# A change to a kernel

A Trainium2 kernel in Tile. Each change is traced through the code before it is run; then its result is given, and at the end why.

## The inputs

From the reference program:

~~~python
D_MODEL = 1024
BATCH = 1
SEQ = 512
DEPTH = 2
N_A = DEPTH // 2
N_B = DEPTH - N_A
CONV_WIDTH = 31
N_HEADS = 8
HEAD_DIM = 64
V_DIM = 2 * HEAD_DIM
QK_WIDTH = 2 * N_HEADS * HEAD_DIM
V_WIDTH = N_HEADS * V_DIM
N_BUCKETS = 32
MAX_DISTANCE = 128
Q_BLOCK = 128
N_EXPERTS = 16
N_GROUPS = 4
EXPERTS_PER_GROUP = N_EXPERTS // N_GROUPS
TOP_K = 2
D_EXPERT = 512
ALPHA = (2.0 * DEPTH) ** 0.25
BETA = (8.0 * DEPTH) ** -0.25
LN_EPS = 1e-5
kernel_name = "yoco_conformer_diffattn_grouped_moe"
_drawn_inputs = setup_inputs
def setup_inputs(seed: int = 0) -> dict:
    key = jax.random.key(seed)
    ks = jax.random.split(key, 32)
    nrm = jax.random.normal
    D, f32 = D_MODEL, jnp.float32
    w_kv_k = nrm(ks[9], (D, QK_WIDTH), f32) * D ** -0.5
    w_kv_v = nrm(ks[10], (D, V_WIDTH), f32) * D ** -0.5 * BETA
    return {
        "x": nrm(ks[0], (BATCH, SEQ, D), f32),
        "a_w_pw1": nrm(ks[1], (N_A, D, 2 * D), f32) * D ** -0.5,
        "a_b_pw1": 0.02 * nrm(ks[2], (N_A, 2 * D), f32),
        "a_w_dw": nrm(ks[3], (N_A, CONV_WIDTH, D), f32) * CONV_WIDTH ** -0.5,
        "a_b_dw": 0.02 * nrm(ks[4], (N_A, D), f32),
        "a_ln_g": 1.0 + 0.02 * nrm(ks[5], (N_A, D), f32),
        "a_ln_b": 0.02 * nrm(ks[6], (N_A, D), f32),
        "a_w_pw2": nrm(ks[7], (N_A, D, D), f32) * D ** -0.5 * BETA,
        "a_b_pw2": 0.02 * nrm(ks[8], (N_A, D), f32),
        "w_kv": jnp.concatenate([w_kv_k, w_kv_v], axis=1),
        "b_w_q": nrm(ks[11], (N_B, D, QK_WIDTH), f32) * D ** -0.5,
        "b_lambda": 0.1 * nrm(ks[12], (N_B, 4, HEAD_DIM), f32),
        "b_subln_g": 1.0 + 0.02 * nrm(ks[13], (N_B, V_DIM), f32),
        "b_w_o": nrm(ks[14], (N_B, V_WIDTH, D), f32) * V_WIDTH ** -0.5 * BETA,
        "rel_bias": 0.5 * nrm(ks[15], (N_BUCKETS, N_HEADS), f32),
        "ln_mix_g": 1.0 + 0.02 * nrm(ks[16], (DEPTH, D), f32),
        "ln_mix_b": 0.02 * nrm(ks[17], (DEPTH, D), f32),
        "ln_ffn_g": 1.0 + 0.02 * nrm(ks[18], (DEPTH, D), f32),
        "ln_ffn_b": 0.02 * nrm(ks[19], (DEPTH, D), f32),
        "router_w": nrm(ks[20], (D, N_EXPERTS), f32) * D ** -0.5,
        "router_bias": 0.01 * nrm(ks[21], (N_EXPERTS,), f32),
        "moe_w_gate": nrm(ks[22], (DEPTH, N_EXPERTS, D, D_EXPERT), f32) * D ** -0.5,
        "moe_w_up": nrm(ks[23], (DEPTH, N_EXPERTS, D, D_EXPERT), f32) * D ** -0.5,
        "moe_w_down": nrm(ks[24], (DEPTH, N_EXPERTS, D_EXPERT, D), f32) * D_EXPERT ** -0.5 * BETA,
    }
def setup_inputs(seed=0):
    import zlib
    import numpy as np
    out = dict(_drawn_inputs(seed))
    spreads = {}
    factors = {'a_b_pw1': 3.638, 'b_subln_g': 4.482}
    for name, (base, spread) in spreads.items():
        noise = np.random.default_rng([zlib.crc32(name.encode()), seed]).standard_normal(out[name].shape)
        drawn = base * np.exp(spread * noise) if base else spread * noise
        out[name] = __import__('jax').numpy.asarray(drawn.astype(out[name].dtype))
    for name, factor in factors.items():
        out[name] = (out[name] * factor).astype(out[name].dtype)
    return out
~~~

## The kernel

This version passes the check below. Parts that the changes do not touch are left out, as marked.

~~~python
import math
from contextlib import ExitStack
import numpy as np
import concourse.bass as bass
import concourse.tile as tile
from concourse import mybir
from concourse._compat import with_exitstack
F32 = mybir.dt.float32
F32R = mybir.dt.float32r
F16 = mybir.dt.float16
I32 = mybir.dt.int32
AF = mybir.ActivationFunctionType
ALU = mybir.AluOpType
AX = mybir.AxisListType
PSUM = bass.MemoryType.PSUM
DRAM = bass.MemoryType.DRAM
P = 128
D = 1024
T = 512
NT = T // P
KC = D // P
TAPS = 31
HEADS = 8
E = 16
NG = 4
F = 512
EPS = 1e-5
ALPHA = 4.0 ** 0.25
LAM0 = 0.8 - 0.6 * math.exp(-0.3 * 1)
BIG = 1.0e30
MAX_EXTRA = 7
RAW = 4
PE_CHUNKS = (5, 6, 7)
C_ID, C_TRI, C_IOTA, C_TID, C_REV, C_EXP, C_T16 = 0, 128, 256, 384, 388, 404, 420
C_W = 676
L_REL = 384
def shape_constants():
# ... lines 38 to 52 left out
    oh = np.zeros((33, L_REL), np.float32)
# ... lines 54 to 61 left out
def trunk(ctx: ExitStack, tc, x, a_w_pw1, a_b_pw1, a_w_dw, a_b_dw, a_ln_g, a_ln_b, a_w_pw2, a_b_pw2,
# ... lines 63 to 66 left out
    V, A, G, S, PE = nc.vector, nc.scalar, nc.gpsimd, nc.sync, nc.tensor
    uid = [0]
    def nm(s):
        uid[0] += 1
        return f"{s}_{uid[0]}"
    cp = ctx.enter_context(tc.tile_pool(name="cp", bufs=1))
# ... lines 73 to 75 left out
    def psum_plan(**tags):
        pst.close()
        p = pst.enter_context(tc.tile_pool(name=nm("ps"), bufs=1, space=PSUM, reuse_waits="tile"))
# ... lines 79 to 81 left out
    dr = ctx.enter_context(tc.tile_pool(name="dr", bufs=1, space=DRAM))
    def pbank(tag, shape):
        p, n = psum[tag]
        return p.tile(shape, F32, tag=tag, name=nm(tag), bufs=n)
    def bank(shape):
        return pbank("mm", shape)
    def tbank(shape):
        return pbank("tp", shape)
    psum_plan(mm=6, tp=2)
    def piece(src, shape):
        raw = ring.tile(shape, F32, tag="raw", name=nm("raw"), bufs=RAW)
        S.dma_start(raw, src)
        hi = ring.tile(shape, F32R, tag="hi", name=nm("hi"))
        lo = ring.tile(shape, F32R, tag="lo", name=nm("lo"))
        A.activation(hi, raw, AF.Copy)
        V.tensor_tensor(lo, raw, hi.bitcast(F32), op=ALU.subtract)
        return hi, lo
    def split(hi, lo, src):
        A.activation(hi, src, AF.Copy)
        V.tensor_tensor(lo, src, hi.bitcast(F32), op=ALU.subtract)
    def dense_pieces(w, c0):
        v = w[:, c0:c0 + 512].rearrange("(h j p) c -> h p j c", h=2, p=P)
        return [piece(v[h], [P, 4, 512]) for h in range(2)]
    def mm3(acc, sh, sl, mh, ml, first, last):
        PE.matmul(acc, sh, mh, start=first, stop=False)
# ... lines 107 to 113 stand in the diff
    cs = cp.tile([P, C_W - P], F32, name="cs")
    G.dma_start(cs, cst[:, P:C_W])
    tid = cs[:, C_TID - P:C_TID - P + NT]
    rev = cs[:, C_REV - P:C_REV - P + E]
    eidx = cs[:, C_EXP - P:C_EXP - P + E]
    mhalf = cp.tile([P, 8], F32, name="mhalf")
    V.memset(mhalf, -0.5)
    ones = cp.tile([P, P], F32, name="ones")
    V.memset(ones, 1.0)
    ones16 = cp.tile([P, P], F16, name="ones16")
    V.memset(ones16, 1.0)
    tri16 = cp.tile([P, P], F16, name="tri16")
# ... lines 126 to 131 stand in the diff
        t = cp.tile([P, 8], F32, tag="rs_t", name=nm("rs_t"), bufs=4)
        if scale is None:
            V.tensor_scalar(t[:, :n], var, EPS, None, op0=ALU.add)
        else:
            V.tensor_scalar(t[:, :n], var, scale, EPS, op0=ALU.mult, op1=ALU.add)
        G.tensor_tensor(dst, t[:, :n], mhalf[:, :n], op=ALU.pow)
    def layer_norm(r, g_bc, b_bc):
        st = cp.tile([P, 2, 6], F32, tag="ln_st", name=nm("ln_st"), bufs=4)
        for h in range(2):
            V.bn_stats(st[:, h], r[:, h * 512:(h + 1) * 512])
        mv = cp.tile([P, 2], F32, tag="ln_mv", name=nm("ln_mv"), bufs=4)
# ... lines 143 to 150 stand in the diff
        return t
    def transpose_tokens(dsts, src, strided):
        v = src.rearrange("t (p j) -> t j p", j=KC) if strided else src.rearrange("t (j p) -> t j p", p=P)
        for h in range(2):
            pt = tbank([P, 4, P])
            for j in range(4):
                PE.transpose(pt[:, j], v[:, 4 * h + j], ident)
# ... lines 158 to 173 stand in the diff
        sel = t4("sel", [P, NT, E])
        V.tensor_tensor(sel, aff, rb[:, None, :].to_broadcast([P, NT, E]), op=ALU.add)
        s5 = sel.rearrange("p t (g a b) -> p (t g) a b", g=NG, a=2)
        mx = t4("gmx", [P, NT * NG, 2])
        mn = t4("gmn", [P, NT * NG, 2])
        V.tensor_tensor(mx, s5[:, :, :, 0], s5[:, :, :, 1], op=ALU.max)
        V.tensor_tensor(mn, s5[:, :, :, 0], s5[:, :, :, 1], op=ALU.min)
# ... lines 181 to 213 stand in the diff
        PE.matmul(pc[:, 0:NT], tri16, msk, start=True, stop=False)
# ... lines 215 to 240 stand in the diff
        for k in (2, 3):
            V.tensor_scalar(nb2, cnt, float(k * P), None, op0=ALU.is_gt)
            V.tensor_tensor(nb, nb, nb2, op=ALU.add)
        nx = t4("nx", [P, 1])
# ... lines 245 to 270 stand in the diff
                                     in_offset=bass.IndirectOffsetOnAxis(ap=ixcol, axis=0),
                                     bounds_check=T - 1, oob_is_err=False)
                return xg
            def transposed(xg):
                xh = mp.tile([P, KC, P], F32R, tag="xgh", name=nm("xgh"))
                xl = mp.tile([P, KC, P], F32R, tag="xgl", name=nm("xgl"))
                transpose_tokens(lambda h, pt: split(xh[:, 4 * h:4 * h + 4], xl[:, 4 * h:4 * h + 4], pt), xg, True)
                return xh, xl
# ... lines 279 to 281 left out
            def halves_out(w):
                v = w.rearrange("(p j) d -> p j d", j=4)
                return [piece(v[:, 2 * h:2 * h + 2], [P, 2, D]) for h in range(2)]
            def project(xh, xl, w):
                acc = bank([P, F])
                for h in range(2):
                    wh, wl = w[h]
                    for j in range(4):
# ... lines 290 to 296 stand in the diff
                A.activation(sg, g, AF.Silu)
                u = project(xh, xl, halves_in(wu))
                hh = mp.tile([P, F], F32, tag="hh", name=nm("hh"))
                V.tensor_tensor(hh, sg, u, op=ALU.mult)
                hT = mp.tile([P, 4, P], F32R, tag="hTh", name=nm("hTh"))
                hL = mp.tile([P, 4, P], F32R, tag="hTl", name=nm("hTl"))
                hv = hh.rearrange("t (p j) -> t j p", j=4)
                pt = tbank([P, 4, P])
                for j in range(4):
                    PE.transpose(pt[:, j], hv[:, j], ident)
                split(hT, hL, pt)
                wdp = halves_out(wd)
                y = mp.tile([P, D], F32, tag="y", name=nm("y"))
                accs = [bank([P, 512]) for _ in range(2)]
                for h in range(2):
                    wh, wl = wdp[h]
                    for n in range(2):
                        c = slice(n * 512, (n + 1) * 512)
                        for j in range(2):
# ... lines 316 to 410 stand in the diff
        xt = [m0.tile([P, D], F32, name=f"xt{b}") for b in range(NT)]
        for b in range(NT):
            S.dma_start(xt[b], x[0, P * b:P * (b + 1)])
        xh = m0.tile([P, KC, T], F32R, tag="Ah", name="xh")
        xl = m0.tile([P, KC, T], F32R, tag="Al", name="xl")
        y = m0.tile([P, KC, T], F32, name="yconv")
# ... lines 417 to 423 stand in the diff
                transpose_tokens(lambda h, pt: split(xh[:, 4 * h:4 * h + 4, tsl], xl[:, 4 * h:4 * h + 4, tsl], pt),
                                 xt[b], False)
            h = ma.tile([P, KC, T + TAPS - 1], F32, name="hglu")
            G.memset(h[:, :, 0:TAPS - 1], 0.0)
            for half in range(2):
                wa = dense_pieces(w1, 512 * half)
                if half == 0:
                    vr = ring.tile([41, P], F32, tag="raw", name="vr", bufs=RAW)
                    A.dma_start(vr[0:16], a_b_pw1[0].rearrange("(c p) -> c p", p=P))
                    A.dma_start(vr[16:24], a_b_dw[0].rearrange("(c p) -> c p", p=P))
                    A.dma_start(vr[24:32], a_ln_g[0].rearrange("(c p) -> c p", p=P))
                    A.dma_start(vr[32:40], a_ln_b[0].rearrange("(c p) -> c p", p=P))
                    A.dma_start(vr[40:41], b_subln_g)
                    wr = ring.tile([TAPS, D], F32, tag="raw", name="wr", bufs=RAW)
                    A.dma_start(wr, a_w_dw[0])
# ... lines 439 to 441 left out
                    for q in range(2):
                        pt = tbank([P, 4, 32])
# ... lines 444 to 447 left out
                accs = []
                for cc in range(4):
                    acc = bank([P, T])
                    for k in range(KC):
                        wh, wl = wa[k // 4]
# ... lines 453 to 455 left out
                wg = dense_pieces(w1, D + 512 * half)
                for cc in range(4):
                    c = 4 * half + cc
                    acc = bank([P, T])
                    for k in range(KC):
                        wh, wl = wg[k // 4]
                        sl = slice(cc * P, (cc + 1) * P)
                        mm3(acc, wh[:, k % 4, sl], wl[:, k % 4, sl], xh[:, k], xl[:, k], k == 0, k == KC - 1)
                    sg = ma.tile([P, T], F32, tag="sig", name=nm("sig"), bufs=1)
# ... lines 465 to 474 left out
            for c in PE_CHUNKS:
# ... lines 476 to 478 left out
                acc = bank([P, T])
# ... lines 480 to 499 left out
        with tc.tile_pool(name="m0b", bufs=1, reuse_waits="tile") as mb:
            w2p = [dense_pieces(w2, 512 * n) for n in range(2)]
            g0 = vec_bc(mb, ln_mix_g[0], "g0")
            b0 = vec_bc(mb, ln_mix_b[0], "b0")
            st = cp.tile([P, NT, 2, 6], F32, name="cst6")
            for hf in range(2):
                for b in range(NT):
                    pt = tbank([P, 4, P])
                    for j in range(4):
                        PE.transpose(pt[:, j], y[:, 4 * hf + j, P * b:P * (b + 1)], ident)
                    V.bn_stats(st[:, b, hf], pt)
            mv = cp.tile([P, NT, 2], F32, name="cmv")
            for b in range(NT):
                V.bn_aggr(mv[:, b], st[:, b])
            rs = cp.tile([P, NT], F32, name="crs")
# ... lines 515 to 550 stand in the diff
            rh = mb.tile([33, L_REL], F32, name="rh")
            A.dma_start(rh, relhot)
            for h in range(HEADS):
                rbc = mb.tile([33, P], F32, tag="rbc", name=nm("rbc"), bufs=2)
                V.tensor_scalar(rbc, ones[0:33], rel[:, h:h + 1], None, op0=ALU.mult)
                pb = tbank([P, L_REL])
                PE.matmul(pb, rbc, rh, start=True, stop=True)
                bb = mb.tile([P, L_REL], F32, tag="bb", name=nm("bb"), bufs=2)
                V.tensor_copy(bb, pb)
                S.dma_start(brel[h], bb)
            lam4 = mb.tile([P, 4, 64], F32, name="lam4")
            A.dma_start(lam4, b_lambda[0][None, :, :].to_broadcast([P, 4, 64]))
            lj = mb.tile([P, 64], F32, name="lj")
            l2 = cp.tile([P, 2], F32, name="l2")
            for i in range(2):
                V.tensor_tensor_reduce(lj, lam4[:, 2 * i], lam4[:, 2 * i + 1], 1.0, 0.0, op0=ALU.mult, op1=ALU.add,
                                       accum_out=l2[:, i:i + 1])
            A.activation(l2, l2, AF.Exp)
            nlam = cp.tile([P, 1], F32, name="nlam")
            V.tensor_tensor(nlam, l2[:, 1:2], l2[:, 0:1], op=ALU.subtract)
            V.tensor_scalar(nlam, nlam, -LAM0, None, op0=ALU.add)
# ... lines 572 to 594 stand in the diff
                tsl = slice(P * b, P * (b + 1))
                acc = bank([P, 512])
                for k in range(KC):
# ... lines 598 to 610 stand in the diff
                for cc in range(4):
                    acc = bank([P, T])
                    sl = slice(cc * P, (cc + 1) * P)
                    for k in range(KC):
                        wh, wl = wa[k // 4]
# ... lines 616 to 621 stand in the diff
        wo = [dense_pieces(b_w_o[0], 512 * n) for n in range(2)]
        lg = cp.tile([P, NT, E], F32, tag="lg", name=nm("lg"))
        psum_plan(sc=2, po=1, tp=2, mm=1)
        row = {}
        def scores(i, h):
            tsl = slice(P * i, P * (i + 1))
            nk = P * (i + 1)
            nbias = min(nk, 2 * P)
            bp = 64 * (h % 2)
            if h == 0:
                row[i] = dict(ob=at.tile([P, HEADS, P], F32, tag="ob", name=nm("ob"), bufs=2),
                              ss=cp.tile([P, HEADS], F32, tag="ss", name=nm("ss"), bufs=2))
            sc = pbank("sc", [P, 2, T])
# ... lines 635 to 654 left out
        def turn(i, h):
            u = row[i, h]
            pt = tbank([P, 4, P])
# ... lines 658 to 681 left out
        def close_row(i):
            tsl = slice(P * i, P * (i + 1))
            xr = at.tile([P, D], F32, tag="xr1", name=nm("xr1"), bufs=1)
# ... lines 685 to 687 left out
            def osplit(h, pt):
                d = slice(4 * h, 4 * h + 4)
                A.activation(oh_[:, d], pt, AF.Copy, scale=sub[:, 0:1])
                V.scalar_tensor_tensor(ol_[:, d], pt, sub[:, 0:1], oh_[:, d].bitcast(F32),
                                       op0=ALU.mult, op1=ALU.subtract)
            transpose_tokens(osplit, row[i]["ob"].rearrange("t h d -> t (h d)"), False)
            yield
            for n in range(2):
                acc = bank([P, 512])
                for k in range(KC):
                    wh, wl = wo[n][k // 4]
                    mm3(acc, oh_[:, k], ol_[:, k], wh[:, k % 4], wl[:, k % 4], k == 0, k == KC - 1)
                c = slice(512 * n, 512 * (n + 1))
                V.scalar_tensor_tensor(xr[:, c], xr[:, c], ALPHA, acc, op0=ALU.mult, op1=ALU.add)
                yield
            layer_norm(xr, g1, b1)
# ... lines 704 to 709 stand in the diff
            if n < len(units):
                scores(*units[n])
            if 0 <= n - 1 < len(units):
                turn(*units[n - 1])
            if n >= 2:
                values(*units[n - 2])
                if todo and next(todo[0], True):
                    todo.pop(0)
                if units[n - 2][1] == HEADS - 1:
                    todo.append(close_row(units[n - 2][0]))
        for gen in todo:
            for _ in gen:
# ... lines 722 to 734 stand in the diff
        "ln_mix_g", "ln_mix_b", "ln_ffn_g", "ln_ffn_b",
        "router_w", "router_bias", "moe_w_gate", "moe_w_up", "moe_w_down"]
def kernel(**inputs):
    import concourse.bacc as bacc
    from concourse.bass_utils import run_bass_kernel_spmd
    nc = bacc.Bacc("TRN2", target_bir_lowering=False, num_devices=1)
    arrays, args = {}, []
    cst, relhot = shape_constants()
    for name in _INS + ["cst", "relhot"]:
        a = np.ascontiguousarray({"cst": cst, "relhot": relhot}[name] if name in ("cst", "relhot") else inputs[name])
        arrays[f"in_{name}"] = a
        args.append(nc.dram_tensor(f"in_{name}", a.shape, mybir.dt.from_np(a.dtype), kind="ExternalInput").ap())
    args.append(nc.dram_tensor("out", (1, T, D), F32, kind="ExternalOutput").ap())
# ... lines 748 to 751 left out
~~~

## The check

Each version is built for the chip and then run in the instruction-level simulator with its race detector on. The run must end, and the outputs must be finite and agree with the reference within bounds. A version can fail by a data race, a semaphore race, a deadlock, NaN or inf, wrong values, a read of memory that it has not written, or a refusal by the build. The simulator fills memory that was never written with NaN and refuses most reads of bytes that still belong to an earlier tile. Tile gives a tile its slot at its first write; tiles of one tag take their slots in the order in which the code first writes them, while other ready work may be reordered; a deadlock over slots is found when the kernel is built.

## Change 1, to the kernel above

~~~diff
--- before.py
+++ after.py
@@ -107,7 +107,7 @@
         PE.matmul(acc, sh, ml, start=False, stop=False)
         PE.matmul(acc, sl, mh, start=False, stop=last)
     xs = [dr.tile([T, D], F32, name=f"xs{i}") for i in range(3)]
-    ys = [dr.tile([2 * T, D], F32, name=f"ys{i}") for i in range(2)]
+    ys = [dr.tile([T, D], F32, name=f"ys{i}") for i in range(2)]
     brel = dr.tile([HEADS, P, L_REL], F32, name="brel")
     ident = cp.tile([P, P], F32, name="ident")
     A.dma_start(ident, cst[:, C_ID:C_ID + P])
@@ -126,6 +126,8 @@
     V.tensor_copy(tri16, cs[:, C_TRI - P:C_TRI - P + P])
     iota1 = cp.tile([P, P], F16, name="iota1")
     V.tensor_copy(iota1, cs[:, C_IOTA - P:C_IOTA - P + P])
+    tidp = cp.tile([P, NT], F16, name="tidp")
+    V.tensor_scalar(tidp, tid, 1.0, None, op0=ALU.add)
     rw = cp.tile([P, KC, E], F32, name="rw")
     rb = cp.tile([P, E], F32, name="rb")
     def rstd_of(dst, var, n, scale=None):
@@ -143,8 +145,12 @@
         V.bn_aggr(mv, st)
         rs = cp.tile([P, 1], F32, tag="ln_rs", name=nm("ln_rs"), bufs=4)
         rstd_of(rs, mv[:, 1:2], 1)
-        V.scalar_tensor_tensor(r, r, mv[:, 0:1], g_bc, op0=ALU.subtract, op1=ALU.mult)
-        V.scalar_tensor_tensor(r, r, rs[:, 0:1], b_bc, op0=ALU.mult, op1=ALU.add)
+        for h in range(2):
+            c = slice(h * 512, (h + 1) * 512)
+            V.scalar_tensor_tensor(r[:, c], r[:, c], mv[:, 0:1], g_bc[:, c], op0=ALU.subtract, op1=ALU.mult)
+        for h in range(2):
+            c = slice(h * 512, (h + 1) * 512)
+            V.scalar_tensor_tensor(r[:, c], r[:, c], rs[:, 0:1], b_bc[:, c], op0=ALU.mult, op1=ALU.add)
     def vec_bc(pool, src, name):
         t = pool.tile([P, D], F32, name=nm(name), tag=name)
         S.dma_start(t, src[None, :].to_broadcast([P, D]))
@@ -158,16 +164,14 @@
             dsts(h, pt)
     def router_logits(lg, tb, xt, pool, bufs=2):
         rxT = pool.tile([P, KC, P], F32, tag="rxT", name=nm("rxT"), bufs=bufs)
-        transpose_tokens(lambda h, pt: A.activation(rxT[:, 4 * h:4 * h + 4], pt, AF.Copy), xt, True)
+        transpose_tokens(lambda h, pt: A.activation(rxT[:, 4 * h:4 * h + 4], pt, AF.Copy), xt, False)
         pl = tbank([P, E])
         for j in range(KC):
             PE.matmul(pl, rxT[:, j], rw[:, j], start=(j == 0), stop=(j == KC - 1))
         V.tensor_copy(lg[:, tb], pl)
+    def t4(name, shape, dt=F32):
+        return cp.tile(shape, dt, tag=name, name=nm(name))
     def route(lg):
-        def t4(name, shape, dt=F32):
-            return cp.tile(shape, dt, tag=name, name=nm(name))
-        def bc(ap):
-            return ap.to_broadcast([P, NT, E])
         rev_b = rev[:, None, :].to_broadcast([P, NT, E])
         aff = t4("aff", [P, NT, E])
         A.activation(aff, lg, AF.Sigmoid)
@@ -181,33 +185,28 @@
         q1 = t4("gq1", [P, NT * NG])
         q2 = t4("gq2", [P, NT * NG])
         q3 = t4("gq3", [P, NT * NG])
-        V.tensor_tensor(q1, mx[:, :, 0], mx[:, :, 1], op=ALU.max)
         V.tensor_tensor(q2, mx[:, :, 0], mx[:, :, 1], op=ALU.min)
         V.tensor_tensor(q3, mn[:, :, 0], mn[:, :, 1], op=ALU.max)
+        V.tensor_tensor(q1, mx[:, :, 0], mx[:, :, 1], op=ALU.max)
         V.tensor_tensor(q2, q2, q3, op=ALU.max)
         V.tensor_tensor(q1, q1, q2, op=ALU.add)
         q1v = q1.rearrange("p (t g) -> p t g", g=NG)
         m1 = t4("gm1", [P, NT, 1])
-        def first_hot(dst, key, revb, n):
+        def first_hot(dst, key, revb, n, op):
             V.tensor_reduce(m1, key, axis=AX.X, op=ALU.max)
             V.tensor_tensor(dst, key, m1.to_broadcast([P, NT, n]), op=ALU.is_equal)
             V.tensor_tensor(dst, dst, revb, op=ALU.mult)
             V.tensor_reduce(m1, dst, axis=AX.X, op=ALU.max)
-            V.tensor_tensor(dst, dst, m1.to_broadcast([P, NT, n]), op=ALU.is_equal)
-        gh = t4("gh", [P, NT, NG])
-        first_hot(gh, q1v, rev[:, None, 0:NG].to_broadcast([P, NT, NG]), NG)
-        pen = t4("gpen", [P, NT, NG])
-        V.tensor_scalar(pen, gh, -1.0, BIG, op0=ALU.add, op1=ALU.mult)
+            V.tensor_tensor(dst, dst, m1.to_broadcast([P, NT, n]), op=op)
+        gn = t4("gn", [P, NT, NG])
+        first_hot(gn, q1v, rev[:, None, 0:NG].to_broadcast([P, NT, NG]), NG, ALU.not_equal)
         s4 = sel.rearrange("p t (g e) -> p t g e", g=NG)
-        gh_b = gh[:, :, :, None].to_broadcast([P, NT, NG, 4])
-        pen_b = pen[:, :, :, None].to_broadcast([P, NT, NG, 4])
-        V.tensor_tensor(s4, s4, gh_b, op=ALU.mult)
-        V.tensor_tensor(s4, s4, pen_b, op=ALU.add)
+        V.scalar_tensor_tensor(s4, gn[:, :, :, None].to_broadcast([P, NT, NG, 4]), -BIG, s4, op0=ALU.mult, op1=ALU.add)
         o1 = t4("o1", [P, NT, E])
         o2 = t4("o2", [P, NT, E])
-        first_hot(o1, sel, rev_b, E)
+        first_hot(o1, sel, rev_b, E, ALU.is_equal)
         V.scalar_tensor_tensor(sel, o1, -4.0 * BIG, sel, op0=ALU.mult, op1=ALU.add)
-        first_hot(o2, sel, rev_b, E)
+        first_hot(o2, sel, rev_b, E, ALU.is_equal)
         msk = t4("msk", [P, NT, E], F16)
         V.tensor_tensor(msk, o1, o2, op=ALU.add)
         pc = bank([P, NT + 1, E])
@@ -215,26 +214,26 @@
         for b in range(NT - 1):
             PE.matmul(pc[:, b + 1:NT], ones16, msk[:, b:b + 1].to_broadcast([P, NT - 1 - b, E]),
                       start=False, stop=(b == NT - 2))
+        pos = t4("pos", [P, NT, E])
+        V.scalar_tensor_tensor(pos, pc[:, 0:NT], 1.0, msk, op0=ALU.add, op1=ALU.mult)
         for b in range(NT):
             PE.matmul(pc[:, NT], ones16, msk[:, b], start=(b == 0), stop=(b == NT - 1))
-        pos = t4("pos", [P, NT, E])
-        V.scalar_tensor_tensor(pos, pc[:, 0:NT], 1.0, msk, op0=ALU.add, op1=ALU.mult)
+        return dict(pos=pos, msk=msk, aff=aff, pc=pc, m1=m1, gt=o1)
+    def route_gates(R):
+        g, m1 = R["gt"], R["m1"]
+        V.tensor_tensor(g, R["aff"], R["msk"], op=ALU.mult)
+        V.tensor_reduce(m1, g, axis=AX.X, op=ALU.add)
+        V.reciprocal(m1, m1)
+        V.tensor_tensor(g, g, m1.to_broadcast([P, NT, E]), op=ALU.mult)
+        gp = t4("gp", [P, NT, E, 3], F16)
+        V.tensor_copy(gp[:, :, :, 0], g)
+        for k in (1, 2):
+            V.tensor_tensor(g, g, gp[:, :, :, k - 1], op=ALU.subtract)
+            V.tensor_scalar(g, g, 4096.0, None, op0=ALU.mult)
+            V.tensor_copy(gp[:, :, :, k], g)
+        R["gp"] = gp
         cnt = t4("cnt", [P, E])
-        V.tensor_copy(cnt, pc[:, NT])
-        pl = t4("pl", [P, NT, E, 2], F16)
-        tid_b = tid[:, :, None].to_broadcast([P, NT, E])
-        V.tensor_scalar(pl[:, :, :, 0], tid_b, 1.0, None, op0=ALU.add)
-        t2 = t4("t2", [P, NT, E])
-        V.tensor_scalar(t2, tid_b, 2.0, 1.0, op0=ALU.mult, op1=ALU.add)
-        V.tensor_tensor(pl[:, :, :, 1], t2, o2, op=ALU.add)
-        gates = t4("gates", [P, NT, 2])
-        V.tensor_tensor(o1, o1, aff, op=ALU.mult)
-        V.tensor_reduce(gates[:, :, 0:1], o1, axis=AX.X, op=ALU.add)
-        V.tensor_tensor(aff, o2, aff, op=ALU.mult)
-        V.tensor_reduce(gates[:, :, 1:2], aff, axis=AX.X, op=ALU.add)
-        V.tensor_tensor(m1, gates[:, :, 0:1], gates[:, :, 1:2], op=ALU.add)
-        V.reciprocal(m1, m1)
-        V.tensor_tensor(gates, gates, m1.to_broadcast([P, NT, 2]), op=ALU.mult)
+        V.tensor_copy(cnt, R["pc"][:, NT])
         nb = t4("nb", [P, E])
         nb2 = t4("nb2", [P, E])
         V.tensor_scalar(nb, cnt, float(P), None, op0=ALU.is_gt)
@@ -245,26 +244,31 @@
         V.tensor_reduce(nx, nb, axis=AX.X, op=ALU.add)
         nxi = t4("nxi", [P, 1], I32)
         V.tensor_copy(nxi, nx)
-        return dict(pos=pos, pl=pl, o2=o2, gates=gates, nb=nb, nxi=nxi, t2=t2)
+        R["nb"], R["nxi"] = nb, nxi
     def moe(l, R, xsrc, ydst):
         with ExitStack() as st:
             mp = st.enter_context(tc.tile_pool(name=f"moe{l}", bufs=2, reuse_waits="tile"))
-            xg_bufs = []
-            for i in range(3):
-                t = mp.tile([P, D], F32, name=nm("xg"), tag=f"xg{i}", bufs=1)
+            xg_bufs = [mp.tile([P, D], F32, name=f"xg{i}_{l}", tag=f"xg{i}", bufs=1) for i in range(3)]
+            for t in xg_bufs:
                 G.memset(t, 0.0)
-                xg_bufs.append(t)
-            def index_tile(ips, n):
-                pad = mp.tile([P, 4, 2], F32, tag="pad", name=nm("pad"))
-                V.tensor_scalar(pad[:, :n], ips, 0.0, 4096.0, op0=ALU.is_equal, op1=ALU.mult)
-                ix = mp.tile([P, 4, 2], I32, tag="ix", name=nm("ix"), bufs=4)
-                V.scalar_tensor_tensor(ix[:, :n], ips, -1.0, pad[:, :n], op0=ALU.add, op1=ALU.add)
-                return ix
             def onehot(pcol):
                 oh = mp.tile([P, NT, P], F16, tag="oh", name=nm("oh"), bufs=3)
                 V.tensor_tensor(oh, iota1[:, None, :].to_broadcast([P, NT, P]),
                                 pcol.to_broadcast([P, NT, P]), op=ALU.is_equal)
                 return oh
+            def slot_rows(ips, n):
+                pad = mp.tile([P, 4], F32, tag="pad", name=nm("pad"))
+                V.tensor_scalar(pad[:, :n], ips, 0.0, 4096.0, op0=ALU.is_equal, op1=ALU.mult)
+                ix = mp.tile([P, 4], I32, tag="ix", name=nm("ix"), bufs=8)
+                V.scalar_tensor_tensor(ix[:, :n], ips, -1.0, pad[:, :n], op0=ALU.add, op1=ALU.add)
+                return ix
+            def slot_gates(gps, n):
+                sg = mp.tile([P, 4], F32, tag="sgate", name=nm("sgate"), bufs=8)
+                t = mp.tile([P, 4], F32, tag="sgt", name=nm("sgt"))
+                V.tensor_scalar(t[:, :n], gps[:, :, 2], 2.0 ** -24, None, op0=ALU.mult)
+                V.scalar_tensor_tensor(t[:, :n], gps[:, :, 1], 2.0 ** -12, t[:, :n], op0=ALU.mult, op1=ALU.add)
+                V.tensor_tensor(sg[:, :n], t[:, :n], gps[:, :, 0], op=ALU.add)
+                return sg
             def gather(ixcol, i):
                 xg = xg_bufs[i % 3]
                 G.indirect_dma_start(out=xg, out_offset=None, in_=xsrc[:, :],
@@ -290,7 +294,7 @@
                         k = 4 * h + j
                         mm3(acc, xh[:, k], xl[:, k], wh[:, j], wl[:, j], k == 0, k == KC - 1)
                 return acc
-            def expert(wg, wu, wd, xT, ixcol):
+            def expert(wg, wu, wd, xT, ixcol, gcol):
                 xh, xl = xT
                 g = project(xh, xl, halves_in(wg))
                 sg = mp.tile([P, F], F32, tag="sg", name=nm("sg"))
@@ -316,95 +320,118 @@
                             k = 2 * h + j
                             mm3(accs[n], hT[:, k], hL[:, k], wh[:, j, c], wl[:, j, c], k == 0, k == 3)
                 for n in range(2):
-                    A.activation(y[:, n * 512:(n + 1) * 512], accs[n], AF.Copy)
+                    A.activation(y[:, n * 512:(n + 1) * 512], accs[n], AF.Copy, scale=gcol)
                 G.indirect_dma_start(out=ydst[:, :], out_offset=bass.IndirectOffsetOnAxis(ap=ixcol, axis=0),
-                                     in_=y, in_offset=None, bounds_check=2 * T - 1, oob_is_err=False)
+                                     in_=y, in_offset=None, bounds_check=T - 1, oob_is_err=False,
+                                     compute_op=ALU.add)
+            rows, gate = {}, {}
+            def find_rows(es, ohs):
+                ips = tbank([P, len(es)])
+                for k, e in enumerate(es):
+                    ohs[e] = onehot(R["pos"][:, :, e:e + 1])
+                    for b in range(NT):
+                        PE.matmul(ips[:, k:k + 1], ohs[e][:, b], tidp[:, b:b + 1], start=(b == 0), stop=(b == NT - 1))
+                t = slot_rows(ips, len(es))
+                for k, e in enumerate(es):
+                    rows[e] = t[:, k:k + 1]
+            def find_gates(es, ohs):
+                gps = tbank([P, len(es), 3])
+                for k, e in enumerate(es):
+                    for b in range(NT):
+                        PE.matmul(gps[:, k], ohs[e][:, b], R["gp"][:, b, e], start=(b == 0), stop=(b == NT - 1))
+                t = slot_gates(gps, len(es))
+                for k, e in enumerate(es):
+                    gate[e] = t[:, k:k + 1]
+            xT, ohs = {}, {}
+            find_rows([0], ohs)
+            xT[0] = transposed(gather(rows[0], 0))
+            find_rows([1], ohs)
+            nxt = gather(rows[1], 1)
+            route_gates(R)
             n_ovf = nc.values_load(R["nxi"][0:1, 0:1], min_val=0, max_val=MAX_EXTRA)
-            ix = {}
-            def prepare(g4):
-                ips = tbank([P, 4, 2])
-                for k in range(4):
-                    e = 4 * g4 + k
-                    oh = onehot(R["pos"][:, :, e:e + 1])
-                    for b in range(NT):
-                        PE.matmul(ips[:, k], oh[:, b], R["pl"][:, b, e], start=(b == 0), stop=(b == NT - 1))
-                t = index_tile(ips, 4)
-                for k in range(4):
-                    ix[4 * g4 + k] = t[:, k]
-            xg, xT = {}, {}
-            prepare(0)
-            xg[0] = gather(ix[0][:, 0:1], 0)
-            xg[1] = gather(ix[1][:, 0:1], 1)
-            xT[0] = transposed(xg[0])
+            find_gates([0, 1], ohs)
+            def extra_block(j):
+                def t(name, shape, dt=F32):
+                    return mp.tile(shape, dt, tag=name, name=nm(name), bufs=1)
+                nb = R["nb"]
+                pre3 = t("pre3", [P, E, E])
+                V.tensor_tensor(pre3, cs[:, C_T16 - P:C_T16 - P + E * E].rearrange("p (a b) -> p a b", a=E),
+                                nb[:, None, :].to_broadcast([P, E, E]), op=ALU.mult)
+                pre = t("pre", [P, E])
+                V.tensor_reduce(pre, pre3, axis=AX.X, op=ALU.add)
+                pin = t("pin", [P, E])
+                V.tensor_tensor(pin, pre, nb, op=ALU.add)
+                s1 = t("ovs1", [P, E])
+                V.tensor_scalar(s1, pre, float(j), None, op0=ALU.is_le)
+                hot = t("ovhot", [P, E])
+                V.scalar_tensor_tensor(hot, pin, float(j), s1, op0=ALU.is_gt, op1=ALU.mult)
+                ev = t("ovev", [P, 1])
+                V.tensor_tensor(s1, hot, eidx, op=ALU.mult)
+                V.tensor_reduce(ev, s1, axis=AX.X, op=ALU.add)
+                ei = t("ovei", [P, 1], I32)
+                V.tensor_copy(ei, ev)
+                er = nc.values_load(ei[0:1, 0:1], engines=(mybir.EngineType.SP,), min_val=0, max_val=E - 1)
+                V.tensor_scalar(s1, pre, -float(P), float(P * (j + 1)), op0=ALU.mult, op1=ALU.add)
+                V.tensor_tensor(s1, s1, hot, op=ALU.mult)
+                off = t("ovoff", [P, 1])
+                V.tensor_reduce(off, s1, axis=AX.X, op=ALU.add)
+                hot_b = hot[:, None, :].to_broadcast([P, NT, E])
+                w3 = t("ovw3", [P, NT, E])
+                pj = t("ovpj", [P, NT, 1])
+                V.tensor_tensor(w3, R["pos"], hot_b, op=ALU.mult)
+                V.tensor_reduce(pj, w3, axis=AX.X, op=ALU.add)
+                V.tensor_scalar(pj, pj, off[:, 0:1], None, op0=ALU.subtract)
+                gj = t("ovgj", [P, NT, 3], F16)
+                gj32 = t("ovgj32", [P, NT, 3])
+                for k in range(3):
+                    V.tensor_tensor(w3, R["gp"][:, :, :, k], hot_b, op=ALU.mult)
+                    V.tensor_reduce(gj32[:, :, k:k + 1], w3, axis=AX.X, op=ALU.add)
+                V.tensor_copy(gj, gj32)
+                oh = onehot(pj)
+                ips = tbank([P, 1])
+                gps = tbank([P, 1, 3])
+                for b in range(NT):
+                    PE.matmul(ips, oh[:, b], tidp[:, b:b + 1], start=(b == 0), stop=(b == NT - 1))
+                for b in range(NT):
+                    PE.matmul(gps[:, 0], oh[:, b], gj[:, b], start=(b == 0), stop=(b == NT - 1))
+                ix = slot_rows(ips, 1)
+                sg = slot_gates(gps, 1)
+                xg = gather(ix[:, 0:1], E + j)
+                return dict(er=er, ix=ix, sg=sg, xg=xg)
+            def run_extra(j, blk):
+                with tc.If(n_ovf > j):
+                    if blk is None:
+                        blk = extra_block(j)
+                    def dyn(w):
+                        return w[l, bass.ds(blk["er"], 1)].rearrange("o a b -> (o a) b")
+                    expert(dyn(moe_w_gate), dyn(moe_w_up), dyn(moe_w_down), transposed(blk["xg"]),
+                           blk["ix"][:, 0:1], blk["sg"][:, 0:1])
+                    if j + 1 < MAX_EXTRA:
+                        run_extra(j + 1, None)
+            groups = {0: [2, 3], 1: [4, 5, 6, 7], 5: [8, 9, 10, 11], 9: [12, 13, 14, 15]}
+            first = None
             for e in range(E):
-                if e % 4 == 0 and e // 4 + 1 < 4:
-                    prepare(e // 4 + 1)
+                if e in groups:
+                    find_rows(groups[e], ohs)
+                    find_gates(groups[e], ohs)
+                cur = nxt
                 if e + 2 < E:
-                    xg[e + 2] = gather(ix[e + 2][:, 0:1], e + 2)
-                expert(moe_w_gate[l, e], moe_w_up[l, e], moe_w_down[l, e], xT[e], ix[e][:, 1:2])
+                    nxt = gather(rows[e + 2], e + 2)
+                expert(moe_w_gate[l, e], moe_w_up[l, e], moe_w_down[l, e], xT[e], rows[e], gate[e])
                 if e + 1 < E:
-                    xT[e + 1] = transposed(xg[e + 1])
-            def extra(j):
-                with tc.If(n_ovf > j):
-                    def t(name, shape, dt=F32):
-                        return mp.tile(shape, dt, tag=name, name=nm(name), bufs=1)
-                    nb = R["nb"]
-                    pre3 = t("pre3", [P, E, E])
-                    V.tensor_tensor(pre3, cs[:, C_T16 - P:C_T16 - P + E * E].rearrange("p (a b) -> p a b", a=E),
-                                    nb[:, None, :].to_broadcast([P, E, E]), op=ALU.mult)
-                    pre = t("pre", [P, E])
-                    V.tensor_reduce(pre, pre3, axis=AX.X, op=ALU.add)
-                    pin = t("pin", [P, E])
-                    V.tensor_tensor(pin, pre, nb, op=ALU.add)
-                    s1 = t("ovs1", [P, E])
-                    V.tensor_scalar(s1, pre, float(j), None, op0=ALU.is_le)
-                    hot = t("ovhot", [P, E])
-                    V.scalar_tensor_tensor(hot, pin, float(j), s1, op0=ALU.is_gt, op1=ALU.mult)
-                    ev = t("ovev", [P, 1])
-                    V.tensor_tensor(s1, hot, eidx, op=ALU.mult)
-                    V.tensor_reduce(ev, s1, axis=AX.X, op=ALU.add)
-                    ei = t("ovei", [P, 1], I32)
-                    V.tensor_copy(ei, ev)
-                    er = nc.values_load(ei[0:1, 0:1], engines=(mybir.EngineType.SP,), min_val=0, max_val=E - 1)
-                    V.tensor_scalar(s1, pre, -float(P), float(P * (j + 1)), op0=ALU.mult, op1=ALU.add)
-                    V.tensor_tensor(s1, s1, hot, op=ALU.mult)
-                    off = t("ovoff", [P, 1])
-                    V.tensor_reduce(off, s1, axis=AX.X, op=ALU.add)
-                    hot_b = hot[:, None, :].to_broadcast([P, NT, E])
-                    w3 = t("ovw3", [P, NT, E])
-                    pj = t("ovpj", [P, NT, 1])
-                    V.tensor_tensor(w3, R["pos"], hot_b, op=ALU.mult)
-                    V.tensor_reduce(pj, w3, axis=AX.X, op=ALU.add)
-                    V.tensor_scalar(pj, pj, off[:, 0:1], None, op0=ALU.subtract)
-                    plj = t("ovplj", [P, NT, 2], F16)
-                    V.tensor_tensor(w3, R["o2"], hot_b, op=ALU.mult)
-                    kk = t("ovkk", [P, NT, 1])
-                    V.tensor_reduce(kk, w3, axis=AX.X, op=ALU.add)
-                    V.tensor_scalar(plj[:, :, 0], tid, 1.0, None, op0=ALU.add)
-                    V.tensor_tensor(plj[:, :, 1:2], kk, R["t2"][:, :, 0:1], op=ALU.add)
-                    oh = onehot(pj)
-                    ips = tbank([P, 1, 2])
-                    for b in range(NT):
-                        PE.matmul(ips[:, 0], oh[:, b], plj[:, b], start=(b == 0), stop=(b == NT - 1))
-                    ixj = index_tile(ips, 1)
-                    xgj = gather(ixj[:, 0, 0:1], E + j)
-                    def dyn(w):
-                        return w[l, bass.ds(er, 1)].rearrange("o a b -> (o a) b")
-                    expert(dyn(moe_w_gate), dyn(moe_w_up), dyn(moe_w_down), transposed(xgj), ixj[:, 0, 1:2])
-                    if j + 1 < MAX_EXTRA:
-                        extra(j + 1)
-            extra(0)
-    def combine(pool, R, xsrc, ysrc, tb, g_bc, b_bc):
-        yt = pool.tile([P, 2, D], F32, tag="yt", name=nm("yt"), bufs=2)
-        S.dma_start(yt, ysrc[2 * P * tb:2 * P * (tb + 1)].rearrange("(p k) d -> p k d", k=2))
-        xr = pool.tile([P, D], F32, tag="xr", name=nm("xr"), bufs=2)
-        S.dma_start(xr, xsrc[P * tb:P * (tb + 1)])
-        r = pool.tile([P, D], F32, tag="cr", name=nm("cr"), bufs=2)
-        A.activation(r, xr, AF.Copy, scale=ALPHA)
-        for k in range(2):
-            V.scalar_tensor_tensor(r, yt[:, k], R["gates"][:, tb, k:k + 1], r, op0=ALU.mult, op1=ALU.add)
+                    xT[e + 1] = transposed(cur)
+                if e == E - 2:
+                    first = extra_block(0)
+            run_extra(0, first)
+    def combine(pool, ysrc, tb, g_bc, b_bc):
+        r = pool.tile([P, D], F32, tag="cr", name=nm("cr"), bufs=4)
+        S.dma_start(r, ysrc[P * tb:P * (tb + 1)])
         layer_norm(r, g_bc, b_bc)
         return r
+    def out_norm(l, st):
+        p = st.enter_context(tc.tile_pool(name=f"on{l}", bufs=1, side="right", reuse_waits="tile"))
+        return vec_bc(p, ln_ffn_g[l], f"gf{l}"), vec_bc(p, ln_ffn_b[l], f"bf{l}")
+    sb0, sb1 = ExitStack(), ExitStack()
     w1 = a_w_pw1[0]
     w2 = a_w_pw2[0]
     with tc.tile_pool(name="m0", bufs=1) as m0:
@@ -417,7 +444,7 @@
         vt = cp.tile([P, 41], F32, name="vt")
         with tc.tile_pool(name="m0a", bufs=1) as ma:
             wT = ma.tile([P, KC, 32], F32, name="wT")
-            A.dma_start(rw, router_w.rearrange("(p j) e -> p j e", j=KC))
+            A.dma_start(rw, router_w.rearrange("(j p) e -> p j e", p=P))
             A.dma_start(rb, router_bias[None, :].to_broadcast([P, E]))
             for b in range(NT):
                 tsl = slice(P * b, P * (b + 1))
@@ -515,36 +542,41 @@
             rstd_of(rs, mv[:, :, 1], NT)
             pm = bank([P, T])
             pr = bank([P, T])
-            for b in range(NT):
-                tsl = slice(P * b, P * (b + 1))
-                dm = mb.tile([P, P], F32, tag="dm", name=nm("dm"), bufs=2)
-                V.tensor_scalar(dm, ident, mv[:, b, 0:1], None, op0=ALU.mult)
-                PE.matmul(pm[:, tsl], ones, dm, start=True, stop=True)
-                d2 = mb.tile([P, P], F32, tag="d2", name=nm("d2"), bufs=2)
-                V.tensor_scalar(d2, ident, rs[:, b:b + 1], None, op0=ALU.mult)
-                PE.matmul(pr[:, tsl], ones, d2, start=True, stop=True)
+            for dst, col in ((pm, mv[:, :, 0:1]), (pr, rs[:, :, None])):
+                dm = mb.tile([P, NT, P], F32, tag="dm", name=nm("dm"), bufs=1)
+                V.tensor_tensor(dm, ident[:, None, :].to_broadcast([P, NT, P]), col.to_broadcast([P, NT, P]), op=ALU.mult)
+                PE.matmul(dst, ones, dm.rearrange("p a b -> p (a b)"), start=True, stop=True)
             sh = m0.tile([P, KC, T], F32R, tag="Ah", name="sh")
             sl_ = m0.tile([P, KC, T], F32R, tag="Al", name="sl")
             lg = cp.tile([P, NT, E], F32, tag="lg", name=nm("lg"))
+            def pw2(acc, b, n, k):
+                wh, wl = w2p[n][k // 4]
+                tsl = slice(P * b, P * (b + 1))
+                mm3(acc, sh[:, k, tsl], sl_[:, k, tsl], wh[:, k % 4], wl[:, k % 4], k == 0, k == KC - 1)
+            early = {(b, n): bank([P, 512]) for b in range(2) for n in range(2)}
+            for c in range(KC):
+                V.tensor_tensor(y[:, c], y[:, c], pm, op=ALU.subtract)
+                V.tensor_tensor(y[:, c], y[:, c], pr, op=ALU.mult)
+                A.activation(y[:, c], y[:, c], AF.Silu, scale=vt[:, 24 + c:25 + c], bias=vt[:, 32 + c:33 + c])
+                split(sh[:, c], sl_[:, c], y[:, c])
+                for b, n in early:
+                    pw2(early[b, n], b, n, c)
             for b in range(NT):
                 tsl = slice(P * b, P * (b + 1))
-                yv = y[:, :, tsl]
-                V.tensor_tensor(yv, yv, pm[:, None, tsl].to_broadcast([P, KC, P]), op=ALU.subtract)
-                V.tensor_tensor(yv, yv, pr[:, None, tsl].to_broadcast([P, KC, P]), op=ALU.mult)
-                for c in range(KC):
-                    A.activation(y[:, c, tsl], y[:, c, tsl], AF.Silu, scale=vt[:, 24 + c:25 + c],
-                                 bias=vt[:, 32 + c:33 + c])
-                split(sh[:, :, tsl], sl_[:, :, tsl], yv)
                 for n in range(2):
-                    acc = bank([P, 512])
-                    for k in range(KC):
-                        wh, wl = w2p[n][k // 4]
-                        mm3(acc, sh[:, k, tsl], sl_[:, k, tsl], wh[:, k % 4], wl[:, k % 4], k == 0, k == KC - 1)
+                    if b < 2:
+                        acc = early[b, n]
+                    else:
+                        acc = bank([P, 512])
+                        for k in range(KC):
+                            pw2(acc, b, n, k)
                     c = slice(512 * n, 512 * (n + 1))
                     V.tensor_tensor(xt[b][:, c], xt[b][:, c], acc, op=ALU.add)
                 layer_norm(xt[b], g0, b0)
                 S.dma_start(xs[0][tsl], xt[b])
-                router_logits(lg, b, xt[b], mb)
+                router_logits(lg, b, xt[b], mb, 1)
+                A.activation(xt[b], xt[b], AF.Copy, scale=ALPHA)
+                S.dma_start(ys[0][tsl], xt[b])
             rel = mb.tile([33, HEADS], F32, name="rel")
             V.memset(rel, 1.0)
             A.dma_start(rel[0:32], rel_bias)
@@ -572,23 +604,29 @@
             sub = cp.tile([P, 1], F32, name="sub")
             V.tensor_scalar(sub, vt[:, 40:41], 1.0 - LAM0, None, op0=ALU.mult)
             R = route(lg)
+    gf, bf = out_norm(0, sb0)
     moe(0, R, xs[0], ys[0])
     with ExitStack() as st:
         xst = ExitStack()
+        vp = st.enter_context(tc.tile_pool(name="m1v", bufs=1, reuse_waits="tile"))
+        vv = vp.tile([P, NT, D], F32, name="vv")
         xp = xst.enter_context(tc.tile_pool(name="m1x", bufs=1, side="right", reuse_waits="tile"))
-        vp = st.enter_context(tc.tile_pool(name="m1v", bufs=1, reuse_waits="tile"))
         xh = xp.tile([P, KC, T], F32R, name="xh1")
         xl = xp.tile([P, KC, T], F32R, name="xl1")
-        vv = vp.tile([P, NT, D], F32, name="vv")
         with tc.tile_pool(name="cmb0", bufs=1, reuse_waits="tile") as cb:
-            gf = vec_bc(cb, ln_ffn_g[0], "gf0")
-            bf = vec_bc(cb, ln_ffn_b[0], "bf0")
             for b in range(NT):
                 tsl = slice(P * b, P * (b + 1))
-                r = combine(cb, R, xs[0], ys[0], b, gf, bf)
+                r = combine(cb, ys[0], b, gf, bf)
                 S.dma_start(xs[1][tsl], r)
                 transpose_tokens(lambda h, pt: split(xh[:, 4 * h:4 * h + 4, tsl], xl[:, 4 * h:4 * h + 4, tsl], pt),
                                  r, False)
+        kq = st.enter_context(tc.tile_pool(name="m1kq", bufs=1, reuse_waits="tile"))
+        kT = kq.tile([P, KC, T], F32, name="kT")
+        qT = kq.tile([P, KC, T], F32, name="qT")
+        bias = kq.tile([P, HEADS, 2 * P], F32, name="bias")
+        br = brel[:, :, :]
+        S.dma_start(bias, bass.AP(tensor=br.tensor, offset=br.offset + P - 1,
+                                  ap=[[L_REL - 1, P], [L_REL * P, HEADS], [1, 2 * P]]))
         for n in range(2):
             wv = dense_pieces(w_kv, D + 512 * n)
             for b in range(NT):
@@ -598,13 +636,6 @@
                     wh, wl = wv[k // 4]
                     mm3(acc, xh[:, k, tsl], xl[:, k, tsl], wh[:, k % 4], wl[:, k % 4], k == 0, k == KC - 1)
                 A.activation(vv[:, b, 512 * n:512 * (n + 1)], acc, AF.Copy)
-        kq = st.enter_context(tc.tile_pool(name="m1kq", bufs=1, reuse_waits="tile"))
-        kT = kq.tile([P, KC, T], F32, name="kT")
-        qT = kq.tile([P, KC, T], F32, name="qT")
-        bias = kq.tile([P, HEADS, 2 * P], F32, name="bias")
-        br = brel[:, :, :]
-        S.dma_start(bias, bass.AP(tensor=br.tensor, offset=br.offset + P - 1,
-                                  ap=[[L_REL - 1, P], [L_REL * P, HEADS], [1, 2 * P]]))
         for dst, w, sc in ((kT, w_kv, 1.0), (qT, b_w_q[0], 0.125)):
             for half in range(2):
                 wa = dense_pieces(w, 512 * half)
@@ -616,6 +647,7 @@
                         mm3(acc, wh[:, k % 4, sl], wl[:, k % 4, sl], xh[:, k], xl[:, k], k == 0, k == KC - 1)
                     A.activation(dst[:, 4 * half + cc], acc, AF.Copy, scale=sc)
         xst.close()
+        sb0.close()
         at = st.enter_context(tc.tile_pool(name="m1a", bufs=1, reuse_waits="tile"))
         g1 = vec_bc(at, ln_mix_g[1], "g1")
         b1 = vec_bc(at, ln_mix_b[1], "b1")
@@ -704,6 +736,8 @@
             S.dma_start(xs[2][tsl], xr)
             yield
             router_logits(lg, i, xr, at, 1)
+            A.activation(xr, xr, AF.Copy, scale=ALPHA)
+            S.dma_start(ys[1][tsl], xr)
         units = [(i, h) for i in reversed(range(NT)) for h in range(HEADS)]
         todo = []
         for n in range(len(units) + 2):
@@ -722,13 +756,13 @@
                 pass
         psum_plan(mm=6, tp=2)
         R = route(lg)
+    gf, bf = out_norm(1, sb1)
     moe(1, R, xs[2], ys[1])
     with tc.tile_pool(name="cmb1", bufs=1, reuse_waits="tile") as cb:
-        gf = vec_bc(cb, ln_ffn_g[1], "gf1")
-        bf = vec_bc(cb, ln_ffn_b[1], "bf1")
         for b in range(NT):
-            r = combine(cb, R, xs[2], ys[1], b, gf, bf)
+            r = combine(cb, ys[1], b, gf, bf)
             S.dma_start(out[0, P * b:P * (b + 1)], r)
+    sb1.close()
     pst.close()
 _INS = ["x", "a_w_pw1", "a_b_pw1", "a_w_dw", "a_b_dw", "a_ln_g", "a_ln_b", "a_w_pw2", "a_b_pw2",
         "w_kv", "b_w_q", "b_lambda", "b_subln_g", "b_w_o", "rel_bias",
~~~

### Trace

**Step 1. Hunks in order.**
- `ys` shrinks from `[2*T, D]` to `[T, D]` (DRAM).
- `tidp`, an F16 `[P, NT]` in `cp`, is new.
- `layer_norm` works in 512-column halves.
- `router_logits` transposes unstrided; `rw` is loaded as `(j p)`. `t4` moves outward.
- `route`: `q1` is reordered, `first_hot` takes `op`, `gn` replaces `gh`/`pen`, and the `pos` read moves ahead of the count matmuls.
- `route_gates`: three fp16 gate parts in `gp`, plus `cnt`, `nb`, `nxi`.
- `moe`: `slot_rows`, `slot_gates`, gated `y`, scatter with `compute_op=ALU.add`, held `ohs`, and `extra_block(0)` hoisted out of the `If`.
- `combine` reads only `ys`; `out_norm` opens a right-side pool.
- Conv tail: one `dm` per statistic, and four `early` banks.
- `m1v`, `kq` and `bias` move; `sb0.close()` and `sb1.close()` are added.
- `xt[b]` and `xr` are scaled by ALPHA and stored to `ys`.

**Step 2. Router layout.** With `strided=False`, `rxT[p, j, t]` is feature `j*128+p`. `router_w.rearrange("(j p) e -> p j e", p=P)` puts that row at `rw[p, j]`. They match. Experts still transpose with `True`, unchanged.

**Step 3. Group choice.** `first_hot` with `not_equal` leaves 0 on the first best group and 1 elsewhere. `-BIG * gn + sel` is `sel` on the chosen group and about -1e30 elsewhere. The first pick then falls by 4e30, below the -1e30 entries, so the second comes from the chosen group.
Is the operand form legal? `gn[:, :, :, None].to_broadcast(...)` has three free dims, but t and g merge (steps 4 and 1), and `s4` is contiguous. The removed `tensor_tensor` used the same shape. The Trainium skill does not say how many dims this opcode's layout takes, so a small doubt stays.

**Step 4. Bank `pc`.** `pc[:, 0:NT]` finishes, `pos` reads it, then `pc[:, NT]` starts with `start=True`. The Trainium skill's PSUM page says the first flag clears bits and not data, so the columns stay valid either way. `cnt` reads `pc[:, NT]` in `route_gates`; until then only `tbank` tiles are taken, so the mm slot is not wanted. VectorE read against PE write is one tile, which Tile orders.

**Step 5. Gate parts.** For g = 0.7 the fp16 error is at most 2^-12; times 4096 it is at most 1. The next residual is scaled likewise. `slot_gates` sums `p0 + p1*2^-12 + p2*2^-24`, which inverts it. A one-hot matmul copies each part exactly. `o1` is reused as `g` only after `msk` was formed, and `aff` is no longer overwritten. Each VectorE instruction there has at most one PSUM input. The gates are sound.

**Step 6. Rows.** `tidp` holds token+1, at most 512 and exact in fp16. An empty slot gives 0, then 4096 - 1 = 4095, above `T - 1`, so both gather and scatter skip it. The gate in an empty slot is 0.

**Step 7. One-hot slots.** `oh` has `bufs=3`, yet `find_rows([4, 5, 6, 7], ohs)` makes four that `find_gates` reads later. Does it lock? Tiles 4, 5, 6 take the slots; tile 7 needs the slot of 4, released after `gps[:, 0]`'s four matmuls on `ohs[4]`. Those come later in the text than the row matmuls of 7, but need only `ohs[4]`, `gp` and a tp slot. `ips` holds one tp bank, first written at k=0; `gps` is the next tp tile and takes the other, whose earlier user is an expert transpose that depends on none of these four one-hots. So `gps[:, 0]` is ready work and may be placed ahead of the row matmuls of 7; tile 4 is then freed, 7 is written, and `ips` completes. First writes stay in tag order. `ips` and `gps` sit in different banks, so their start flags do not disturb each other.
This closes only through the stated reordering; a strict textual PE order would lock. For [0], [1] and [2, 3], three slots suffice once the first gates run.

**Step 8. Pipeline indices.** e=0: rows 2, 3 found; `cur` = gather of 1, `nxt` = gather of 2. e=1: rows 4 to 7 found, gather 3. e=6: gather 8, found at e=5. e=10: gather 12, found at e=9. e=13: gather 15. e=14: `cur` is gather 15 (buffer 0), giving `xT[15]`. The extra gather 16 uses buffer 1, last read for expert 13's transpose. All names exist before use.

**Step 9. Hoisted extra block.** With no overflow, `nb` is zero, `hot` is zero, `ei` is 0, `pj` is 0, and no one-hot matches if `iota1` starts at 1 (its constant is left out, but the passing `pos + 1` coding relies on it). The gather then skips every row and `xg` keeps written data. With overflow, the arithmetic equals the removed block's. The SP load of `er` waits on VectorE work depending only on `nb`. Tiles with `bufs=1` have their last accessor before j=1 in the `If`; `ix` and `sgate` have 8 slots.

**Step 10. Scatter add.** The Trainium skill's DMA page says accumulate belongs to GpSimd, that duplicate indices lose sums, and that an accumulate beside another access of the bytes must wait for it. Within one expert block each token occurs once. Across blocks every scatter names `ydst[:, :]`, so Tile sees write-after-write; the ALPHA store `S.dma_start(ys[0][tsl], xt[b])` precedes on the same tile. `combine` reads after. The sum is ALPHA·x plus the two gated outputs, as before.

**Step 11. In-place scaling.** `A.activation(xt[b], xt[b], AF.Copy, scale=ALPHA)` follows the `xs` store and router transposes as write-after-read on a tracked tile. `xr` is alike; with `bufs=1` the next row waits for the `ys` store.

**Step 12. Conv tail banks.** `pm`, `pr` and four `early` banks make 6 of mm=6. At b=2 `bank` needs `pm`'s slot, last read at c=7, already past. Each early group owns its bank, so interleaving over c is safe. `dm` with `bufs=1` is reused after the first matmul. `ones`·diag yields `mv[j, b]` in column `b*128+j`, correct. All four `w2p` pieces were already held together.

**Step 13. Pools.** Right side: `on0`, then `m1x`; `xst.close()` precedes `sb0.close()`, last in first out. `kq` opens after `cmb0` closes. The two vectors add 8 KiB during projections, where `m1v`, `kq` and `m1x` need 16 + 40 + 32 KiB; the ring sizes are left out, so the total cannot be formed. `bias` still reads `brel` after its writes.

**Step 14. Weighing.** No certain fault was found. The riskiest new access is the accumulating scatter, closed by the whole-tensor `out=ydst[:, :]`. Next come the four held one-hots on three slots, closed by `gps[:, 0]` being ready, and then the broadcast operand of step 3. The forecast is a pass, with a slot deadlock as the main alternative.

Verdict before the run: it passes the check (chance of passing: 77 in 100).

### Result

The version passed the check.

## Why change 1 passed

A near version deadlocked:

~~~text
DeadlockException: Deadlock detected!
Tile ix_825_4732 (needed by I-4674, BassTileConditionalBlock from kernel.py::402) is waiting for a slot of tag 'ix' of pool 'moe0' (bufs=4); only 1 of that tag's slots is held (by ix_746_4385), but this control-flow block can't start until as many are free as its body uses.
If the tiles on a line above must be live at the same time, raise bufs= for their tag or give some of them another tag.
  line 782, in kernel: with tile.TileContext(nc) as tc:
~~~

From that version to this one:

~~~diff
--- before.py
+++ after.py
@@ -260,9 +260,9 @@
                 pad = mp.tile([P, 4], F32, tag="pad", name=nm("pad"))
                 V.tensor_scalar(pad[:, :n], ips, 0.0, 4096.0, op0=ALU.is_equal, op1=ALU.mult)
-                ix = mp.tile([P, 4], I32, tag="ix", name=nm("ix"), bufs=4)
+                ix = mp.tile([P, 4], I32, tag="ix", name=nm("ix"), bufs=8)
                 V.scalar_tensor_tensor(ix[:, :n], ips, -1.0, pad[:, :n], op0=ALU.add, op1=ALU.add)
                 return ix
             def slot_gates(gps, n):
-                sg = mp.tile([P, 4], F32, tag="sgate", name=nm("sgate"), bufs=4)
+                sg = mp.tile([P, 4], F32, tag="sgate", name=nm("sgate"), bufs=8)
                 t = mp.tile([P, 4], F32, tag="sgt", name=nm("sgt"))
                 V.tensor_scalar(t[:, :n], gps[:, :, 2], 2.0 ** -24, None, op0=ALU.mult)
@@ -398,5 +398,5 @@
                 sg = slot_gates(gps, 1)
                 xg = gather(ix[:, 0:1], E + j)
-                return dict(er=er, ix=ix, sg=sg, xT=transposed(xg))
+                return dict(er=er, ix=ix, sg=sg, xg=xg)
             def run_extra(j, blk):
                 with tc.If(n_ovf > j):
@@ -405,5 +405,5 @@
                     def dyn(w):
                         return w[l, bass.ds(blk["er"], 1)].rearrange("o a b -> (o a) b")
-                    expert(dyn(moe_w_gate), dyn(moe_w_up), dyn(moe_w_down), blk["xT"],
+                    expert(dyn(moe_w_gate), dyn(moe_w_up), dyn(moe_w_down), transposed(blk["xg"]),
                            blk["ix"][:, 0:1], blk["sg"][:, 0:1])
                     if j + 1 < MAX_EXTRA:
~~~

The likeliest break is the hoist of block 0 out of `tc.If(n_ovf > j)`. `first = extra_block(0)` writes an `ix` and an `sgate` tile that `expert` reads inside the conditional, so they are held across its entry. The body's nested calls, j = 1 to 6 under `MAX_EXTRA = 7`, make six more of each.

The message states the rule: the block "can't start until as many are free as its body uses". In the near version `ix` had `bufs=4`. One slot was held, by `ix_746_4385` (likely block 0's tile), so three were free. Now `bufs=8` on both tags leaves seven free for six.

The old kernel had `ix` at `bufs=4` with seven tiles in the body. What protected it was that `extra(0)` built everything inside the `If`, so none was held from outside; that the demand is then capped at `bufs` is inferred from its passing.

The near version also returned `xT=transposed(xg)`, holding one of two `xgh` and `xgl` slots across the entry, which would likely stop next (not run). Now `xg=xg` is returned and `transposed(blk["xg"])` runs inside; `xg` sits in fixed tiles with no new first write. The `bufs=1` scratch tiles are finished with before the `If`.

On a chip. No chip run of this version is shown, and a pass in the simulator leaves that open.

The trace in hindsight. The pass was forecast, but the decisive point was barely argued. Step 9 noted "`ix` and `sgate` have 8 slots" without counting one held plus six in the body, seven of eight, or the rule for entering the conditional; it also never asked where `transposed` runs.

Step 9 is false in "the arithmetic equals the removed block's": `off` and `pj` match, but the `plj` and `kk` payload gave way to `gj` and `tidp`.

The run settles step 3's operand doubt for the build and simulator, step 7's four one-hots on three slots, and step 13's space. Step 7 rested on the stated reordering, step 9's no-overflow case on the left-out `iota1` constant.

To carry over. When work is hoisted out of a Tile conditional whose nested body uses the same tags, then for each tag with a tile held across its entry, add the tiles held to those its whole body makes, and compare with the tag's `bufs`.
